# A change to a kernel

A Trainium2 kernel in Tile. Each change is traced through the code before it is run; then its result is given, and at the end why.

## The inputs

From the reference program:

~~~python
D_MODEL = 1024
BATCH = 1
SEQ = 2048
DEPTH = 1
CHUNK = 64
MIX_WIDTH = D_MODEL
POOL_WIDTH = MIX_WIDTH // 2
POOL_WINDOWS = (2, 4, 8, 16)
POOL_GROUPS = len(POOL_WINDOWS)
POOL_GROUP_DIM = POOL_WIDTH // POOL_GROUPS
DN_WIDTH = MIX_WIDTH - POOL_WIDTH
DN_HEADS = 4
DN_HEAD_DIM = DN_WIDTH // DN_HEADS
CONV_K = 4
IN_COLS = POOL_WIDTH + 4 * DN_WIDTH + 2 * DN_HEADS
MEM_LEN = 256
XA_HEADS = 4
XA_HEAD_DIM = D_MODEL // XA_HEADS
D_FF = 4 * D_MODEL
EPS = 1e-6
kernel_name = "hymba_pool_gdn_memxattn_layer"
_drawn_inputs = setup_inputs
def setup_inputs(seed: int = 0) -> dict:
    key = jax.random.key(seed)
    ks = jax.random.split(key, 24)
    def nrm(k, shape, scale):
        return jax.random.normal(k, shape, jnp.float32) * scale
    def gain(k, shape):
        return 1.0 + 0.05 * jax.random.normal(k, shape, jnp.float32)
    L = DEPTH
    return {
        "x": nrm(ks[0], (BATCH, SEQ, D_MODEL), 1.0),
        "mem": nrm(ks[1], (BATCH, MEM_LEN, D_MODEL), 1.0),
        "norm_mix_g": gain(ks[2], (L, D_MODEL)),
        "w_in": nrm(ks[3], (L, D_MODEL, IN_COLS), D_MODEL ** -0.5),
        "w_pool": nrm(ks[4], (L, POOL_GROUPS, POOL_GROUP_DIM, POOL_GROUP_DIM), POOL_GROUP_DIM ** -0.5),
        "pool_scale": gain(ks[5], (L, POOL_WIDTH)),
        "conv_w": nrm(ks[6], (L, CONV_K, 3 * DN_WIDTH), CONV_K ** -0.5),
        "a_log": jnp.log(jax.random.uniform(ks[7], (L, DN_HEADS), jnp.float32, 1.0, 16.0)),
        "dt_bias": 0.5 + 0.1 * jax.random.normal(ks[8], (L, DN_HEADS), jnp.float32),
        "dn_out_norm_g": gain(ks[9], (L, DN_HEAD_DIM)),
        "w_out": nrm(ks[10], (L, MIX_WIDTH, D_MODEL), MIX_WIDTH ** -0.5),
        "norm_xattn_g": gain(ks[11], (L, D_MODEL)),
        "mem_norm_g": gain(ks[12], (L, D_MODEL)),
        "w_xq": nrm(ks[13], (L, D_MODEL, D_MODEL), D_MODEL ** -0.5),
        "w_xk": nrm(ks[14], (L, D_MODEL, D_MODEL), D_MODEL ** -0.5),
        "w_xv": nrm(ks[15], (L, D_MODEL, D_MODEL), D_MODEL ** -0.5),
        "w_xo": nrm(ks[16], (L, D_MODEL, D_MODEL), D_MODEL ** -0.5),
        "norm_mlp_g": gain(ks[17], (L, D_MODEL)),
        "w_up": nrm(ks[18], (L, D_MODEL, D_FF), D_MODEL ** -0.5),
        "w_down": nrm(ks[19], (L, D_FF, D_MODEL), D_FF ** -0.5),
        "final_norm_g": gain(ks[20], (D_MODEL,)),
    }
def setup_inputs(seed=0):
    import zlib
    import numpy as np
    out = dict(_drawn_inputs(seed))
    spreads = {}
    factors = {'dt_bias': 8.0,
     'dn_out_norm_g': 3.243,
     'norm_xattn_g': 8.0,
     'mem_norm_g': 8.0,
     'norm_mlp_g': 6.526}
    for name, (base, spread) in spreads.items():
        noise = np.random.default_rng([zlib.crc32(name.encode()), seed]).standard_normal(out[name].shape)
        drawn = base * np.exp(spread * noise) if base else spread * noise
        out[name] = __import__('jax').numpy.asarray(drawn.astype(out[name].dtype))
    for name, factor in factors.items():
        out[name] = (out[name] * factor).astype(out[name].dtype)
    return out
~~~

## The kernel

This version passes the check below. Parts that the changes do not touch are left out, as marked.

~~~python
from contextlib import ExitStack
import concourse.bass as bass
import concourse.tile as tile
from concourse import bass_utils, mybir
from concourse.masks import make_identity
from concourse._compat import with_exitstack
F32 = mybir.dt.float32
F32R = mybir.dt.float32r
BF16 = mybir.dt.bfloat16
AF = mybir.ActivationFunctionType
ALU = mybir.AluOpType
P = 128
S = 2048
D = 1024
DFF = 4096
MEM = 256
H = 4
TB = 512
NB = S // TB
NT = TB // P
KC = D // P
EPS = 1e-6
WINDOWS = (2, 4, 8, 16)
C_U, C_Q, C_K, C_V, C_Z = 0, 512, 1024, 1536, 2048
SW = 1056
G1, K1, K2, Q1, V1, HN, VO, TS, ND, PD = 3, 3, 2, 4, 5, (17, 17, 17, 16), 4, 0, 3, 1
@with_exitstack
def hymba_layer(ctx: ExitStack, tc: tile.TileContext, x, mem, norm_mix_g, w_in, w_pool, pool_scale, conv_w,
                a_log, dt_bias, dn_out_norm_g, w_out, norm_xattn_g, mem_norm_g, w_xq, w_xk, w_xv, w_xo,
                norm_mlp_g, w_up, w_down, final_norm_g, out):
    nc = tc.nc
    x, mem, out = x[0], mem[0], out[0]
    w_in, w_pool, conv_w, w_out = w_in[0], w_pool[0], conv_w[0], w_out[0]
    w_xq, w_xk, w_xv, w_xo, w_up, w_down = w_xq[0], w_xk[0], w_xv[0], w_xo[0], w_up[0], w_down[0]
    const = ctx.enter_context(tc.tile_pool(name="const", bufs=1))
    wp = ctx.enter_context(tc.tile_pool(name="wp", bufs=3))
    sm = ctx.enter_context(tc.tile_pool(name="sm", bufs=2))
    dram = ctx.enter_context(tc.tile_pool(name="dram", bufs=1, space=bass.MemoryType.DRAM))
    ps_acc = ctx.enter_context(tc.tile_pool(name="ps_acc", bufs=4, space=bass.MemoryType.PSUM))
    ps_tr = ctx.enter_context(tc.tile_pool(name="ps_tr", bufs=2, space=bass.MemoryType.PSUM))
    ps_dl = ctx.enter_context(tc.tile_pool(name="ps_dl", bufs=2, space=bass.MemoryType.PSUM))
    yT_d = [dram.tile([D, TB], F32, tag=f"yT_d{i}", name=f"yT_d{i}") for i in range(NB)]
    wop_d = dram.tile([TB, D], F32, tag="wop_d", name="wop_d")
    wqk_d = dram.tile([D, D], F32, tag="wqk_d", name="wqk_d")
# ... lines 45 to 50 stand in the diff
        return ps_tr.tile([P, 512], F32, tag="tr", name=nm)
    def dl_tile(nm):
        return ps_dl.tile([P, 512], F32, tag="dl", name=nm)
    ident = const.tile([P, P], F32, tag="ident", name="ident")
    make_identity(nc, ident)
    ones = const.tile([P, P], F32, tag="ones", name="ones")
    nc.vector.memset(ones, 1.0)
    mhalf = const.tile([P, 16], F32, tag="mhalf", name="mhalf")
    nc.vector.memset(mhalf, -0.5)
    def wsplit(src, a, n, nm):
        raw = wp.tile([P, SW], F32, tag="w32", name=f"ws_{nm}")[:, :a * n]
        nc.sync.dma_start(raw.rearrange("p (a n) -> p a n", a=a), src)
        hi = wp.tile([P, SW], F32R, tag="whi", name=f"wh_{nm}")[:, :a * n]
        lo = wp.tile([P, SW], F32R, tag="wlo", name=f"wl_{nm}")[:, :a * n]
        split_ps(hi, lo, raw)
        return hi.rearrange("p (a n) -> p a n", a=a), lo.rearrange("p (a n) -> p a n", a=a)
    def split_ps(hi, lo, ps, gain=None):
        if gain is None:
            nc.scalar.copy(hi, ps)
            nc.vector.tensor_tensor(lo, ps, hi.bitcast(F32), ALU.subtract)
        else:
            nc.scalar.activation(hi, ps, AF.Copy, scale=gain)
            nc.vector.scalar_tensor_tensor(lo, ps, gain, hi.bitcast(F32), ALU.mult, ALU.subtract)
    def mm3(ps, lh, ll, rh, rl, first, last):
        nc.tensor.matmul(ps, lhsT=lh, rhs=rh, start=first, stop=False)
        nc.tensor.matmul(ps, lhsT=lh, rhs=rl, start=False, stop=False)
        nc.tensor.matmul(ps, lhsT=ll, rhs=rh, start=False, stop=last)
    def powmh(dst, src, add):
        nc.scalar.activation(dst, src, AF.Copy, bias=add)
        nc.gpsimd.tensor_tensor(dst, dst, mhalf[:, :dst.shape[-1]], ALU.pow)
    def rms_scale(dst, src, nm):
        ss = sm.tile([P, 1], F32, tag="ss", name=f"ss_{nm}", bufs=4)
        nc.scalar.activation(dst, src, AF.Square, scale=1.0 / 32, accum_out=ss)
        rs = sm.tile([P, 1], F32, tag="rs", name=f"rs_{nm}", bufs=4)
# ... lines 85 to 91 stand in the diff
    with ExitStack() as actx:
        dp = actx.enter_context(tc.tile_pool(name="dp", bufs=1))
        d2 = actx.enter_context(tc.tile_pool(name="d2", bufs=2))
        def transposed_operand(src_tiles, ntok, gain, nm):
            res = []
            per = 512 // ntok
            for d0 in range(0, KC, per):
                hi = hp.tile([P, 512], F32R, tag="hhi", name=f"hhi_{nm}_{d0}")
                lo = hp.tile([P, 512], F32R, tag="hlo", name=f"hlo_{nm}_{d0}")
                for dd in range(per):
                    d = d0 + dd
                    pt = tr_tile(f"ptr_{nm}_{d}")
                    for t, st in enumerate(src_tiles):
                        nc.tensor.transpose(pt[:, t * P:(t + 1) * P], st[:, d * P:(d + 1) * P], ident)
                    sl = slice(dd * ntok, (dd + 1) * ntok)
                    split_ps(hi[:, sl], lo[:, sl], pt[:, :ntok], gain[:, d:d + 1])
                    res.append((hi[:, sl], lo[:, sl]))
            return res
        threads = []
        def step():
            for th in list(threads):
                try:
                    next(th)
                except StopIteration:
                    threads.remove(th)
# ... lines 117 to 119 left out
        def hold(n):
            for _ in range(n):
                yield
        class Blk:
            pass
        def x_load(b):
            bk = Blk()
            bk.xts = []
            for t in range(NT):
                xt = xp.tile([P, D], F32, tag="xt", name=f"xt_{b}_{t}")
                nc.sync.dma_start(xt, x[b * TB + t * P:b * TB + (t + 1) * P, :])
                jk = d2.tile([P, D], BF16, tag="jk", name=f"jk_{b}_{t}", bufs=1)
                rs = rms_scale(jk, xt, f"x{b}_{t}")
# ... lines 133 to 139 stand in the diff
        nc.tensor.transpose(gps[:, :KC], gst, ident[:KC, :KC])
# ... lines 141 to 161 stand in the diff
        Dm = dp.tile([P, 16, P], F32, tag="Dm", name="Dm")
        nc.vector.memset(Dm, 0.0)
        halo = dp.tile([P, 12, 3], F32, tag="halo", name="halo")
        nc.vector.memset(halo, 0.0)
        uhalo = dp.tile([P, 4, 15], F32, tag="uhalo", name="uhalo")
        nc.vector.memset(uhalo, 0.0)
        VR = 77
        vec = const.tile([P, VR], F32, tag="vec", name="vec")
        g_xat, g_mem, g_mlp = vec[:, 0:8], vec[:, 8:16], vec[:, 16:24]
        g_psc, g_dn = vec[:, 24:28], vec[:, 28:29]
        g_cv = vec[:, 29:77].rearrange("p (j c) -> p j c", j=4)
# ... lines 173 to 179 stand in the diff
                r0 += n
            nc.sync.dma_start(vst[r0:r0 + 48, :], conv_w.rearrange("j (c p) -> (j c) p", p=P))
            nc.sync.dma_start(dtb, dt_bias.partition_broadcast(P))
            nc.sync.dma_start(nega, a_log.partition_broadcast(P))
            vps = tr_tile("vps")
            nc.tensor.transpose(vps[:, :VR], vst, ident[:VR, :VR])
            nc.vector.tensor_copy(vec, vps[:, :VR])
            nc.scalar.activation(nega, nega, AF.Exp)
            nc.vector.tensor_scalar_mul(nega, nega, -1.0)
        def proj_tm(b, bk, c0, n, done):
            if b == 0 and n == 264:
                ws = ws0
            else:
                ws = [wsplit(w_in_v[:, 4 * i:4 * i + 4, c0:c0 + n], 4, n, f"in{b}_{c0}_{i}") for i in range(2)]
            for t in range(NT):
                ps = acc_tile(f"ptm{b}_{c0}_{t}")
                for k in range(KC):
                    wh, wl = ws[k // 4]
                    mm3(ps[:, :n], bk.hn[k][0][:, t * P:(t + 1) * P], bk.hn[k][1][:, t * P:(t + 1) * P],
                        wh[:, k % 4, :], wl[:, k % 4, :], k == 0, k == KC - 1)
                done(t, ps)
                yield
        def proj_cm(b, bk, c0, done):
            for cc in range(0, 512, 256):
                ws = [wsplit(w_in_v[:, 4 * i:4 * i + 4, c0 + cc:c0 + cc + 256], 4, 256, f"in{b}_{c0 + cc}_{i}")
                      for i in range(2)]
                for c in range(2):
                    ps = acc_tile(f"pcm{b}_{c0 + cc}_{c}")
                    for k in range(KC):
                        wh, wl = ws[k // 4]
# ... lines 210 to 275 left out
            raw = cvp.tile([P, 527], F32, tag="raw", name=f"raw_{b}_{ch}")
# ... lines 277 to 466 left out
        def y_tile(b, bk, t):
# ... lines 468 to 485 left out
            py = tr_tile(f"py_{b}_{t}")
            for h in range(H):
                nc.tensor.transpose(py[:, h * P:(h + 1) * P], zt[t][:, h, :], ident)
            yst = d2.tile([P, H, P], F32, tag="wv", name=f"yst_{b}_{t}")
            nc.scalar.activation(yst, py.rearrange("p (h c) -> p h c", h=H), AF.Copy, scale=g_dn)
            nc.scalar.dma_start(yT_d[b][TB:D, t * P:(t + 1) * P].rearrange("(h p) s -> p h s", p=P), yst)
        def pool_group(b, g, ps):
            w = WINDOWS[g]
            raw = cvp.tile([P, 527], F32, tag="raw", name=f"rawu_{b}_{g}")
            nc.gpsimd.tensor_copy(raw[:, 0:15], uhalo[:, g, :])
            nc.scalar.copy(raw[:, 15:527], ps)
            if b < NB - 1:
                nc.gpsimd.tensor_copy(uhalo[:, g, :], raw[:, 512:527])
            cur, sh, off = raw, 1, 0
            while sh < w:
                nxt = cvp.tile([P, 527], F32, tag="cac" if sh in (1, 4) else "sT", name=f"pl_{b}_{g}_{sh}")
                off += sh
                nc.gpsimd.tensor_tensor(nxt[:, off:527], cur[:, off:527], cur[:, off - sh:527 - sh], ALU.add)
                cur, sh = nxt, sh * 2
            po = cvp.tile([P, 527], F32, tag="cac", name=f"po_{b}_{g}")
            nc.vector.scalar_tensor_tensor(po[:, 0:512], cur[:, 15:527], 1.0 / w, raw[:, 15:527],
                                           ALU.mult, ALU.subtract)
            if b == 0:
                nc.vector.tensor_tensor(po[:, 0:w], cur[:, 15:15 + w], invc[:, 0:w], ALU.mult)
                nc.vector.tensor_tensor(po[:, 0:w], po[:, 0:w], raw[:, 15:15 + w], ALU.subtract)
            nc.gpsimd.dma_start(yT_d[b][g * P:(g + 1) * P, :], po[:, 0:512])
        hcnt = [0]
        def ht(nm):
            hcnt[0] ^= 1
# ... lines 515 to 525 stand in the diff
            yield
            for g in range(4):
                wpT = nxt
                if g < 3:
                    nxt = transposed(g + 1)
                for hf in range(2):
                    wo = ht(f"wo_{g}_{hf}")
                    nc.sync.dma_start(wo, w_out[g * P:(g + 1) * P, hf * 512:(hf + 1) * 512])
                    wn = ht(f"wn_{g}_{hf}")
                    pw = acc_tile(f"pw_{g}_{hf}")
                    nc.tensor.matmul(pw, lhsT=wpT, rhs=wo, start=True, stop=True)
                    nc.scalar.copy(wn, pw)
                    nc.scalar.dma_start(wop_d[g * P:(g + 1) * P, hf * 512:(hf + 1) * 512], wn)
                yield
        def mem_proj(wsrc, dst, nm):
            mts = []
            for t in range(2):
                ss = sm.tile([P, 2], F32, tag="ss2", name=f"ss2_{nm}_{t}")
                halves = []
                for i in range(2):
                    mt = ht(f"mt_{nm}_{t}_{i}")
                    nc.sync.dma_start(mt, mem[t * P:(t + 1) * P, i * 512:(i + 1) * 512])
                    jk = d2.tile([P, 512], BF16, tag="jk", name=f"jkm_{nm}_{t}_{i}", bufs=1)
                    nc.scalar.activation(jk, mt, AF.Square, scale=1.0 / 32, accum_out=ss[:, i:i + 1])
                    halves.append(mt)
                rs = sm.tile([P, 1], F32, tag="rs", name=f"rsm_{nm}_{t}", bufs=4)
                nc.gpsimd.tensor_tensor(rs, ss[:, 0:1], ss[:, 1:2], ALU.add)
                powmh(rs, rs, EPS)
                for mt in halves:
                    nc.vector.tensor_scalar_mul(mt, mt, rs)
# ... lines 556 to 559 left out
                hi = hp.tile([P, 512], F32R, tag="hhi", name=f"mhi_{nm}_{d0}")
                lo = hp.tile([P, 512], F32R, tag="hlo", name=f"mlo_{nm}_{d0}")
# ... lines 562 to 591 left out
                hi = hp.tile([P, 512], F32R, tag="hhi", name=f"{nm}hi_{i}")
                lo = hp.tile([P, 512], F32R, tag="hlo", name=f"{nm}lo_{i}")
# ... lines 594 to 600 left out
            def prep(h):
                qs = []
                for i in range(4):
                    q_ = ht(f"wq_{h}_{i}").rearrange("p (k e) -> p k e", k=2)
                    nc.sync.dma_start(q_, wq_v[:, 2 * i:2 * i + 2, h * 256:(h + 1) * 256])
                    qs.append(q_)
                wqT = []
                for e in range(2):
                    hi = wp.tile([P, SW], F32R, tag="whi", name=f"wqh_{h}_{e}")
                    lo = wp.tile([P, SW], F32R, tag="wlo", name=f"wql_{h}_{e}")
                    for i in range(2):
                        pt = tr_tile(f"pwq_{h}_{e}_{i}")
                        for k in range(4):
                            nc.tensor.transpose(pt[:, k * P:(k + 1) * P],
                                                qs[2 * i + k // 2][:, k % 2, e * P:(e + 1) * P], ident)
                        split_ps(hi[:, i * 512:(i + 1) * 512], lo[:, i * 512:(i + 1) * 512], pt)
                    wqT.append((hi, lo))
                return wqT
# ... lines 619 to 651 left out
        for b in range(NB):
# ... lines 653 to 690 left out
            else:
# ... lines 692 to 694 left out
                opp = rctx.enter_context(tc.tile_pool(name="opp", bufs=8, side="right", reuse_waits="tile"))
        def op_tile(b, nm):
            pool = opp if b % 2 == 0 else hp
            return (pool.tile([P, TB], F32R, tag="hhi", name=f"{nm}h"),
                    pool.tile([P, TB], F32R, tag="hlo", name=f"{nm}l"))
        def gemm_tm(op, wsrc, nk, evac, nm, split_end=False):
            for hf in range(2):
                pss = [acc_tile(f"{nm}a{hf}_{t}") for t in range(NT)]
                def part(t, k2, wh, wl):
                    for kk in range(2):
                        k = k2 + kk
                        oh, ol = op[k]
                        mm3(pss[t], oh[:, t * P:(t + 1) * P], ol[:, t * P:(t + 1) * P], wh[:, kk, :], wl[:, kk, :],
                            k == 0, k == nk - 1)
                end = nk - 4 if split_end and hf == 1 else nk
                for k2 in range(0, end, 2):
                    wh, wl = wsplit(wsrc(k2, hf), 2, 512, f"{nm}{hf}_{k2}")
                    for t in range(NT):
                        part(t, k2, wh, wl)
                    yield
                ws = [wsplit(wsrc(k2, hf), 2, 512, f"{nm}{hf}_{k2}") for k2 in range(end, nk, 2)]
                for t in range(NT):
                    for i, (wh, wl) in enumerate(ws):
                        part(t, end + 2 * i, wh, wl)
                    evac(t, hf, pss[t])
        def row_pair(w):
            v = w.rearrange("(k p) c -> p k c", p=P)
            return lambda k2, hf: v[:, k2:k2 + 2, hf * 512:(hf + 1) * 512]
        def norm_T(b, gain, key):
            hs, nm = st[b]["h"], f"{key}{b}"
            ts = []
            for t in range(NT):
                hn_ = bp["tp"].tile([P, D], F32, tag="hn", name=f"hn{nm}_{t}", bufs=4)
                rs = rms_scale(hn_, hs[t], f"{nm}_{t}")
                nc.vector.tensor_scalar_mul(hn_, hs[t], rs)
                ts.append(hn_)
            res = st[b][key] = []
            yield from hold(ND)
            for d in range(KC):
                hi, lo = op_tile(b, f"{nm}_{d}")
                pt = tr_tile(f"pn{nm}_{d}")
                for t in range(NT):
                    nc.tensor.transpose(pt[:, t * P:(t + 1) * P], ts[t][:, d * P:(d + 1) * P], ident)
                split_ps(hi, lo, pt, gain[:, d:d + 1])
# ... lines 739 to 744 stand in the diff
        wqk_r, vwo_r, wdn_r = row_pair(wqk_d), row_pair(vwo_d), row_pair(w_down)
        wup_v = w_up.rearrange("(k p) c -> p k c", p=P)
        def stage_out(b):
            ops = []
            for k2 in range(0, KC, 2):
                for i in range(2):
# ... lines 751 to 757 stand in the diff
                    ops.append((hi, lo))
                yield
            def load_h():
                if "h" not in st[b]:
                    hs = [bp["hpl"].tile([P, D], F32, tag="h", name=f"h{b}_{t}") for t in range(NT)]
                    parts = ((nc.sync, 0, 512), (nc.gpsimd, 512, D)) if b == 0 else ((nc.gpsimd, 0, D),)
                    for eng, c0, c1 in parts:
                        for t in range(NT):
                            eng.dma_start(hs[t][:, c0:c1], x[b * TB + t * P:b * TB + (t + 1) * P, c0:c1])
                    st[b]["h"] = hs
                return st[b]["h"]
            if "hpl" in bp:
                load_h()
            def evac(t, hf, ps):
                hs = load_h()
                sl = slice(hf * 512, (hf + 1) * 512)
                nc.vector.tensor_tensor(hs[t][:, sl], ps, hs[t][:, sl], ALU.add)
# ... lines 775 to 789 stand in the diff
                nc.vector.tensor_reduce(mx, psv, mybir.AxisListType.X, ALU.max)
                nc.vector.tensor_scalar_mul(mx, mx, -0.0625)
                sx = sm.tile([P, 2], F32, tag="sx", name=f"sx{b}_{t}_{hf}", bufs=4)
                for i in range(2):
                    nc.scalar.activation(pr[:, i, :], psv[:, i, :], AF.Exp, bias=mx[:, i:i + 1],
                                         scale=0.0625, accum_out=sx[:, i:i + 1])
                nc.vector.reciprocal(sx, sx)
                for i in range(2):
                    nc.vector.tensor_scalar_mul(pr[:, i, :], pr[:, i, :], sx[:, i:i + 1])
            yield from gemm_tm(st[b]["q"], wqk_r, KC, evac, f"s{b}")
        def stage_pt(b):
            prs = st[b]["pr"]
            pT = st[b]["pT"] = []
            yield from hold(PD)
            for c in range(KC):
                hi, lo = op_tile(b, f"p{b}_{c}")
                pt = tr_tile(f"pp{b}_{c}")
                for t in range(NT):
                    nc.tensor.transpose(pt[:, t * P:(t + 1) * P],
                                        prs[c // 4][t][:, c // 2 % 2, c % 2 * P:c % 2 * P + P], ident)
                split_ps(hi, lo, pt)
                pT.append((hi, lo))
                if c % 2 == 1:
                    yield
        def stage_pv(b):
            hs = st[b]["h"]
            def evac(t, hf, ps):
# ... lines 817 to 875 stand in the diff
            if n >= VO:
                next(first)
        for _ in range(4):
            if threads:
                next(first)
                step()
                for _ in range(TS):
# ... lines 883 to 916 stand in the diff
_OUTS = [((1, S, D), 'float32')]
def kernel(**inputs):
    import numpy as _np
    import concourse.bacc as _bacc
    import concourse.tile as _tile
    from concourse import mybir as _mybir
    from concourse.bass_utils import run_bass_kernel_spmd as _run
    nc = _bacc.Bacc("TRN2", target_bir_lowering=False, num_devices=1)
    arrays, args = {}, []
    for name in _INS:
        a = _np.ascontiguousarray(inputs[name])
        arrays[f"in_{name}_dram"] = a
        args.append(nc.dram_tensor(f"in_{name}_dram", a.shape, _mybir.dt.from_np(a.dtype), kind="ExternalInput").ap())
    for i, (shape, dtype) in enumerate(_OUTS):
        dt = _mybir.dt.from_np(_np.dtype(dtype))
        args.append(nc.dram_tensor(f"out_{i}_dram", shape, dt, kind="ExternalOutput").ap())
# ... lines 933 to 937 left out
~~~

## The check

Each version is built for the chip and then run in the instruction-level simulator with its race detector on. The run must end, and the outputs must be finite and agree with the reference within bounds. A version can fail by a data race, a semaphore race, a deadlock, NaN or inf, wrong values, a read of memory that it has not written, or a refusal by the build. The simulator fills memory that was never written with NaN and refuses most reads of bytes that still belong to an earlier tile. Tile gives a tile its slot at its first write; tiles of one tag take their slots in the order in which the code first writes them, while other ready work may be reordered; a deadlock over slots is found when the kernel is built. The race detector takes semaphore waits and drains, with what follows from them, as order. Queue order serves between TensorE's matmuls and transposes, except in the row-tile case below; on another engine it does not order a compute instruction's write after an earlier compute instruction's read, whatever the distance. It also counts as data races, when nothing orders them, two engines on one PSUM bank and 32-partition quadrant, reads included; two matmuls from different row tiles of one tiling mode into one bank and quadrant; and two Pool instructions in which different Q7 cores both read or both write the same 16 partitions, the cores being counted from each operand's start partition. A wait on an engine's compute instruction covers its earlier compute instructions. Most reads of SBUF or PSUM bytes last written under another tensor's name are refused, padding included.

## Change 1, to the kernel above

~~~diff
--- before.py
+++ after.py
@@ -45,6 +45,10 @@
     vwo_d = dram.tile([D, D], F32, tag="vwo_d", name="vwo_d")
     kTm_d = dram.tile([D, MEM], F32, tag="kTm_d", name="kTm_d")
     vTm_d = dram.tile([D, MEM], F32, tag="vTm_d", name="vTm_d")
+    h_d = [dram.tile([TB, D], F32, tag=f"h_d{i}", name=f"h_d{i}") for i in range(NB)]
+    n3_d = [dram.tile([D, TB], F32, tag=f"n3_d{i}", name=f"n3_d{i}") for i in range(NB)]
+    nT_d = [dram.tile([7, 2, P, 2048], F32, tag=f"nT_d{i}", name=f"nT_d{i}") for i in range(NB // 2)]
+    wdT_d = [dram.tile([7, 2, P, 2048], F32, tag=f"wdT_d{i}", name=f"wdT_d{i}") for i in range(DFF // D)]
     def acc_tile(nm):
         return ps_acc.tile([P, 512], F32, tag="acc", name=nm)
     def tr_tile(nm):
@@ -85,7 +89,8 @@
         powmh(rs, ss, EPS)
         return rs
     w_in_v = w_in.rearrange("(k p) c -> p k c", p=P)
-    hp = ctx.enter_context(tc.tile_pool(name="hp", bufs=8, side="right"))
+    hctx = ctx.enter_context(ExitStack())
+    hp = hctx.enter_context(tc.tile_pool(name="hp", bufs=8, side="right"))
     rctx = ctx.enter_context(ExitStack())
     xp = rctx.enter_context(tc.tile_pool(name="xp", bufs=4, side="right"))
     cvp = rctx.enter_context(tc.tile_pool(name="cvp", bufs=2, side="right"))
@@ -133,7 +138,7 @@
                 nc.vector.tensor_scalar_mul(xt, xt, rs)
                 bk.xts.append(xt)
             return bk
-        gst = sm.tile([P, P], F32, tag="wpT", name="gst")[:KC, :]
+        gst = dp.tile([P, P], F32, tag="wpT", name="gst", bufs=2)[:KC, :]
         nc.scalar.dma_start(gst, norm_mix_g.rearrange("o (k p) -> (o k) p", p=P))
         nxt_blk = x_load(0)
         gps = tr_tile("gps")
@@ -141,21 +146,21 @@
         g_mix = const.tile([P, KC], F32, tag="g_mix", name="g_mix")
         nc.vector.tensor_copy(g_mix, gps[:, :KC])
         ws0 = [wsplit(w_in_v[:, 4 * i:4 * i + 4, C_Z + 256:C_Z + 520], 4, 264, f"in0_{C_Z + 256}_{i}") for i in range(2)]
-        inc4 = const.tile([P, H, P], F32, tag="inc4", name="inc4")
+        inc4 = dp.tile([P, H, P], F32, tag="inc4", name="inc4")
         nc.gpsimd.memset(inc4, 1.0)
         nc.gpsimd.affine_select(out=inc4, in_=inc4, pattern=[[0, H], [1, P]], base=0, channel_multiplier=-1,
                                 compare_op=ALU.is_ge, fill=0.0)
-        gt = const.tile([P, P], F32, tag="gt", name="gt")
+        gt = dp.tile([P, P], F32, tag="gt", name="gt")
         nc.gpsimd.memset(gt, 1.0)
         nc.gpsimd.affine_select(out=gt, in_=gt, pattern=[[-1, P]], base=-1, channel_multiplier=1,
                                 compare_op=ALU.is_ge, fill=0.0)
-        gtr = const.tile([P, P], F32R, tag="gtr", name="gtr")
+        gtr = dp.tile([P, P], F32R, tag="gtr", name="gtr")
         nc.gpsimd.tensor_copy(gtr, gt)
-        offm = const.tile([P, P], F32, tag="offm", name="offm")
+        offm = dp.tile([P, P], F32, tag="offm", name="offm")
         nc.vector.memset(offm, 1.0)
         for q4 in range(4):
             nc.vector.memset(offm[32 * q4:32 * q4 + 32, 32 * q4:32 * q4 + 32], 0.0)
-        invc = const.tile([P, 16], F32, tag="invc", name="invc")
+        invc = dp.tile([P, 16], F32, tag="invc", name="invc")
         for j in range(16):
             nc.vector.memset(invc[:, j:j + 1], 1.0 / (j + 1))
         Sst = dp.tile([P, H, P], F32, tag="Sst", name="Sst")
@@ -173,7 +178,7 @@
         dtb = const.tile([P, H], F32, tag="dtb", name="dtb")
         nega = const.tile([P, H], F32, tag="nega", name="nega")
         def load_consts():
-            vst = sm.tile([P, P], F32, tag="wpl", name="vst")[:VR, :]
+            vst = dp.tile([P, P], F32, tag="wpl", name="vst", bufs=2)[:VR, :]
             r0 = 0
             for src, n in ((norm_xattn_g, 8), (mem_norm_g, 8), (norm_mlp_g, 8), (pool_scale, 4), (dn_out_norm_g, 1)):
                 nc.sync.dma_start(vst[r0:r0 + n, :], src.rearrange("o (k p) -> (o k) p", p=P))
@@ -515,11 +520,11 @@
             return hp.tile([P, 512], F32, tag="hhi" if hcnt[0] else "hlo", name=nm)
         def w_pool_out():
             def transposed(g):
-                wpl = sm.tile([P, P], F32, tag="wpl", name=f"wpl_{g}")
+                wpl = dp.tile([P, P], F32, tag="wpl", name=f"wpl_{g}", bufs=2)
                 nc.sync.dma_start(wpl, w_pool[g])
                 pwt = tr_tile(f"pwt_{g}")
                 nc.tensor.transpose(pwt[:, :P], wpl, ident)
-                wpT = sm.tile([P, P], F32, tag="wpT", name=f"wpT_{g}")
+                wpT = dp.tile([P, P], F32, tag="wpT", name=f"wpT_{g}", bufs=2)
                 nc.scalar.activation(wpT, pwt[:, :P], AF.Copy, scale=g_psc[:, g:g + 1])
                 return wpT
             nxt = transposed(0)
@@ -739,6 +744,50 @@
                 res.append((hi, lo))
                 if d % 2 == 1:
                     yield
+        def norm_raw(b):
+            hs, nm = st[b]["h"], f"m{b}"
+            ts = []
+            for t in range(NT):
+                hn_ = bp["tp"].tile([P, D], F32, tag="hn", name=f"hn{nm}_{t}", bufs=4)
+                rs = rms_scale(hn_, hs[t], f"{nm}_{t}")
+                nc.vector.tensor_scalar_mul(hn_, hs[t], rs)
+                ts.append(hn_)
+                nc.sync.dma_start(h_d[b][t * P:(t + 1) * P, :], hs[t])
+            yield from hold(ND)
+            pool = opp if b % 2 == 0 else hp
+            for d in range(KC):
+                pt = tr_tile(f"pn{nm}_{d}")
+                for t in range(NT):
+                    nc.tensor.transpose(pt[:, t * P:(t + 1) * P], ts[t][:, d * P:(d + 1) * P], ident)
+                nr = pool.tile([P, TB], F32, tag="hhi" if d % 2 else "hlo", name=f"nr{b}_{d}")
+                nc.scalar.activation(nr, pt, AF.Copy, scale=g_mlp[:, d:d + 1])
+                nc.sync.dma_start(n3_d[b][d * P:(d + 1) * P, :], nr)
+                if d % 2 == 1:
+                    yield
+        def combos(srcs, dst, nm):
+            for c in range(4):
+                y11, y12, y21, y22 = [bp["prp"].tile([P, TB], F32, tag="pw", name=f"pw_{nm}_{c}_{i}", bufs=7)
+                                      for i in range(4)]
+                for t_, (kh, nh) in ((y11, (0, 0)), (y12, (0, 1)), (y21, (1, 0)), (y22, (1, 1))):
+                    nc.sync.dma_start(t_, srcs(kh * 4 + c, nh))
+                t1, t2, t4 = [bp["prp"].tile([P, TB], F32, tag="pw", name=f"pt_{nm}_{c}_{i}", bufs=7) for i in range(3)]
+                nc.gpsimd.tensor_tensor(t1, y12, y11, ALU.subtract)
+                nc.gpsimd.tensor_tensor(t2, y22, t1, ALU.subtract)
+                nc.gpsimd.tensor_tensor(t4, y21, t2, ALU.subtract)
+                nc.gpsimd.tensor_tensor(y12, y22, y12, ALU.subtract)
+                sl = slice(c % 2 * TB, c % 2 * TB + TB)
+                sh = slice(1024 + c % 2 * TB, 1024 + c % 2 * TB + TB)
+                for j, t_ in ((1, y11), (2, y21), (3, y22), (5, t1), (6, t2), (7, y12), (4, t4)):
+                    hi = bp["prp"].tile([P, TB], F32R, tag="ph", name=f"ph_{nm}_{c}_{j}", bufs=3)
+                    nc.scalar.copy(hi, t_)
+                    nc.vector.tensor_tensor(t_, t_, hi.bitcast(F32), ALU.subtract)
+                    nc.sync.dma_start(dst[j - 1, c // 2, :, sl], hi.bitcast(F32))
+                    nc.sync.dma_start(dst[j - 1, c // 2, :, sh], t_)
+                yield
+        def combos_n3(sb):
+            return combos(lambda k, nh: n3_d[2 * sb + nh][k * P:(k + 1) * P, :], nT_d[sb], f"n{sb}")
+        def combos_wd(g):
+            return combos(lambda k, nh: w_down[g * D + k * P:g * D + (k + 1) * P, nh * TB:(nh + 1) * TB], wdT_d[g], f"w{g}")
         st = [dict() for _ in range(NB)]
         bp = {}
         wop_v, wor_v = row_pair(wop_d), row_pair(w_out)
@@ -751,7 +800,7 @@
                     if b == 0:
                         raw = ht(f"ys_{b}_{k2 + i}")
                     else:
-                        raw = bp["apl"].tile([P, TB], F32, tag="hi", name=f"ys_{b}_{k2 + i}")
+                        raw = bp["apl"].tile([P, TB], F32, tag="lo" if b % 2 else "hi", name=f"ys_{b}_{k2 + i}")
                     (nc.gpsimd if b == 0 else nc.sync).dma_start(raw, yT_d[b][(k2 + i) * P:(k2 + i + 1) * P, :])
                     hi, lo = op_tile(b, f"y{b}_{k2 + i}")
                     split_ps(hi, lo, raw)
@@ -775,15 +824,9 @@
             yield from gemm_tm(ops, lambda k2, hf: wop_v(k2, hf) if k2 < 4 else wor_v(k2, hf), KC, evac, f"o{b}")
         def stage_sc(b):
             prs = st[b]["pr"] = [[None] * NT for _ in range(2)]
-            whole = [None] * NT
             def evac(t, hf, ps):
                 psv = ps.rearrange("p (h m) -> p h m", h=2)
-                if b < 2:
-                    pr = bp["apl"].tile([P, TB], F32, tag="lo" if b else "hi", name=f"pr{b}_{t}_{hf}")
-                else:
-                    if hf == 0:
-                        whole[t] = bp["tp"].tile([P, D], F32, tag="hn", name=f"pr{b}_{t}", bufs=4)
-                    pr = whole[t][:, hf * TB:(hf + 1) * TB]
+                pr = bp["apl"].tile([P, TB], F32, tag="lo" if b % 2 else "hi", name=f"pr{b}_{t}_{hf}")
                 pr = pr.rearrange("p (h m) -> p h m", h=2)
                 prs[hf][t] = pr
                 mx = sm.tile([P, 2], F32, tag="mx", name=f"mx{b}_{t}_{hf}", bufs=4)
@@ -817,59 +860,6 @@
                 sl = slice(hf * 512, (hf + 1) * 512)
                 nc.vector.tensor_tensor(hs[t][:, sl], ps, hs[t][:, sl], ALU.add)
             yield from gemm_tm(st[b]["pT"], vwo_r, KC, evac, f"v{b}")
-        def stage_mlp(b, qt):
-            n3, hs = st[b]["m"], st[b]["h"]
-            aT = []
-            for f2 in range(qt * 8, qt * 8 + 8, 2):
-                ws = [wsplit(wup_v[:, 4 * i:4 * i + 4, f2 * P:(f2 + 2) * P], 4, 256, f"up{b}_{f2}_{i}") for i in range(2)]
-                for ff in range(2):
-                    ps = dl_tile(f"pup{b}_{f2}_{ff}")
-                    for k in range(KC):
-                        wh, wl = ws[k // 4]
-                        mm3(ps, wh[:, k % 4, ff * P:(ff + 1) * P], wl[:, k % 4, ff * P:(ff + 1) * P],
-                            n3[k][0], n3[k][1], k == 0, k == KC - 1)
-                    r_ = bp["tp"].tile([P, TB], F32, tag="r", name=f"r{b}_{f2}_{ff}")
-                    nc.scalar.activation(r_, ps, AF.Relu)
-                    nc.vector.tensor_tensor(r_, r_, r_, ALU.mult)
-                    hi = bp["apl"].tile([P, TB], F32R, tag="hi", name=f"ah{b}_{f2}_{ff}")
-                    lo = bp["apl"].tile([P, TB], F32R, tag="lo", name=f"al{b}_{f2}_{ff}")
-                    split_ps(hi, lo, r_)
-                    aT.append((hi, lo))
-                    yield
-            def evac(t, hf, ps):
-                sl = slice(hf * 512, (hf + 1) * 512)
-                nc.vector.tensor_tensor(hs[t][:, sl], ps, hs[t][:, sl], ALU.add)
-            half = [None] * NT
-            def finish(t):
-                ss, o_ = half[t]
-                rows = out[b * TB + t * P:b * TB + (t + 1) * P, :]
-                nc.scalar.activation(o_[:, :512], o_[:, :512], AF.Copy, scale=ss)
-                nc.sync.dma_start(rows[:, :512], o_[:, :512])
-                nc.vector.scalar_tensor_tensor(o_[:, 512:], hs[t][:, 512:], ss, gfin[:, 512:], ALU.mult, ALU.mult)
-                nc.sync.dma_start(rows[:, 512:], o_[:, 512:])
-            def fin_evac(t, hf, ps):
-                evac(t, hf, ps)
-                sl = slice(hf * 512, (hf + 1) * 512)
-                if hf == 0:
-                    o_ = bp["tp"].tile([P, D], F32, tag="hn", name=f"of{b}_{t}", bufs=4)
-                    s0 = sm.tile([P, 1], F32, tag="fs", name=f"fs{b}_{t}", bufs=4)
-                    nc.scalar.activation(o_[:, 512:], hs[t][:, sl], AF.Square, scale=1.0 / 32, accum_out=s0)
-                    nc.gpsimd.tensor_scalar_add(s0, s0, EPS)
-                    nc.vector.tensor_tensor(o_[:, sl], hs[t][:, sl], gfin[:, sl], ALU.mult)
-                    half[t] = (s0, o_)
-                    return
-                s0, o_ = half[t]
-                ss = sm.tile([P, 1], F32, tag="ss", name=f"fr{b}_{t}", bufs=4)
-                nc.scalar.activation(o_[:, sl], hs[t][:, sl], AF.Square, scale=1.0 / 32, accum_out=ss)
-                nc.vector.tensor_tensor(ss, ss, s0, ALU.add)
-                nc.gpsimd.tensor_tensor(ss, ss, mhalf[:, :1], ALU.pow)
-                half[t] = (ss, o_)
-                if t > 0:
-                    finish(t - 1)
-                if t == NT - 1:
-                    finish(t)
-            yield from gemm_tm(aT, lambda k2, hf: wdn_r(qt * 8 + k2, hf), 8, fin_evac if qt == 3 else evac, f"d{b}_{qt}",
-                               split_end=b == NB - 1 and qt == 3)
         first = stage_out(0)
         for n, _ in enumerate(mem_vo()):
             step()
@@ -883,34 +873,188 @@
                     step()
         while threads:
             step()
-    for nm, nb_ in (("hpl", 8), ("tp", 2), ("apl", 10), ("gfp", 1)):
-        bp[nm] = ctx.enter_context(tc.tile_pool(name=nm, bufs=nb_, reuse_waits="tile"))
-    def run(main, side=iter(())):
+    bp["hpl"] = ctx.enter_context(tc.tile_pool(name="hpl", bufs=8, reuse_waits="tile"))
+    bctx = ctx.enter_context(ExitStack())
+    for nm, nb_ in (("tp", 4), ("apl", 8), ("prp", 7)):
+        bp[nm] = bctx.enter_context(tc.tile_pool(name=nm, bufs=nb_, reuse_waits="tile"))
+    def run(main, *sides):
         for _ in main:
-            next(side, None)
-        for _ in side:
-            pass
-    gfin = bp["gfp"].tile([P, D], F32, tag="gfin", name="gfin")
-    nc.gpsimd.dma_start(gfin, final_norm_g.partition_broadcast(P))
+            for sd in sides:
+                next(sd, None)
+        for sd in sides[:1]:
+            for _ in sd:
+                pass
+    def chain_of(*gens):
+        for g_ in gens:
+            yield from g_
+    bg = chain_of(combos_wd(0), combos_wd(1), combos_n3(0), combos_wd(2), combos_wd(3))
+    def slow():
+        while True:
+            for _ in range(3):
+                yield
+            next(bg, None)
+    bgs = slow()
     run(first)
-    run(stage_out(1), norm_T(0, g_xat, "q"))
-    run(stage_sc(0), norm_T(1, g_xat, "q"))
-    run(stage_sc(1), stage_pt(0))
-    run(stage_pv(0), stage_pt(1))
-    run(stage_pv(1), norm_T(0, g_mlp, "m"))
-    for b in range(NB):
-        nb = b + 1 if b + 1 < NB else None
-        mid = nb and b > 0
-        run(stage_mlp(b, 0))
-        if mid:
-            run(stage_out(nb))
-        run(stage_mlp(b, 1), norm_T(nb, g_xat, "q") if mid else iter(()))
-        if mid:
-            run(stage_sc(nb))
-        run(stage_mlp(b, 2), stage_pt(nb) if mid else iter(()))
-        if mid:
-            run(stage_pv(nb))
-        run(stage_mlp(b, 3), norm_T(nb, g_mlp, "m") if nb else iter(()))
+    run(stage_out(1), norm_T(0, g_xat, "q"), bgs)
+    run(stage_sc(0), norm_T(1, g_xat, "q"), bgs)
+    run(stage_sc(1), stage_pt(0), bgs)
+    run(stage_pv(0), stage_pt(1), bgs)
+    run(stage_pv(1), norm_raw(0), bgs)
+    run(stage_out(2), norm_raw(1), bgs)
+    run(stage_out(3), norm_T(2, g_xat, "q"), bgs)
+    run(stage_sc(2), norm_T(3, g_xat, "q"), bgs)
+    run(stage_sc(3), stage_pt(2), bgs)
+    run(stage_pv(2), stage_pt(3), bgs)
+    run(stage_pv(3), norm_raw(2), bgs)
+    for _ in bg:
+        pass
+    for _ in norm_raw(3):
+        pass
+    for _ in combos_n3(1):
+        pass
+    bctx.close()
+    rctx.close()
+    hctx.close()
+    ap_ = ctx.enter_context(tc.tile_pool(name="ap", bufs=10, reuse_waits="tile"))
+    wx = ctx.enter_context(tc.tile_pool(name="wx", bufs=3, reuse_waits="tile"))
+    gfp = ctx.enter_context(tc.tile_pool(name="gfp", bufs=1, reuse_waits="tile"))
+    win = [ctx.enter_context(tc.tile_pool(name=f"win{i}", bufs=2, side="right", reuse_waits="tile")) for i in range(2)]
+    gfin = gfp.tile([P, D], F32, tag="gfin", name="gfin")
+    nc.sync.dma_start(gfin, final_norm_g.partition_broadcast(P))
+    ORDER = (1, 2, 6, 7, 5, 4, 3)
+    steps = [(sb, g, kind, j) for sb in range(NB // 2) for g in range(DFF // D) for kind in ("u", "d") for j in ORDER]
+    mac = {}
+    def macro(n):
+        return mac.setdefault(steps[n][:3], {})
+    def wtile(pool, tag, nm, dt=F32, **kw):
+        return pool.tile([P, 1024], dt, tag=tag, name=nm, **kw)
+    nraw = [0]
+    def loads(n):
+        sb, g, kind, j = steps[n]
+        m, nm = macro(n), f"{n}"
+        if kind == "u" and j in (1, 2, 6):
+            for q in {1: ("11",), 2: ("12",), 6: ("21", "22")}[j]:
+                k0, f0 = (4 if q[1] == "2" else 0), g * D + (TB if q[0] == "2" else 0)
+                m[q] = []
+                for i in range(2):
+                    tag = ("w32", "whi", "wlo", "wx")[nraw[0] % 4]
+                    nraw[0] += 1
+                    t_ = (wx if tag == "wx" else wp).tile([P, SW if tag != "wx" else 1024], F32, tag=tag,
+                                                         name=f"x{q}_{nm}_{i}")[:, :1024]
+                    nc.sync.dma_start(t_.rearrange("p (k f) -> p k f", k=2), wup_v[:, k0 + 2 * i:k0 + 2 * i + 2, f0:f0 + TB])
+                    m[q].append(t_)
+        src = nT_d[sb] if kind == "u" else wdT_d[g]
+        T = m.setdefault("T", {})[j] = []
+        for i in range(2):
+            th = wtile(win[n % 2], "th", f"th_{nm}_{i}", F32R)
+            tl = wtile(win[n % 2], "tl", f"tl_{nm}_{i}", F32R)
+            nc.sync.dma_start(th.bitcast(F32), src[j - 1, i, :, :1024])
+            nc.sync.dma_start(tl.bitcast(F32), src[j - 1, i, :, 1024:])
+            T.append((th, tl))
+    def prep(n):
+        sb, g, kind, j = steps[n]
+        m, nm = macro(n), f"{n}"
+        if kind == "d" and j == 1:
+            up = mac[(sb, g, "u")]
+            m["11"], m["12"], m["21"], m["22"] = up["c11"], up["c21"], up["c12"], up["c22"]
+        eng = nc.gpsimd if kind == "u" else nc.vector
+        if j == 6:
+            m["N"] = []
+            for i in range(2):
+                if kind == "u":
+                    n_ = wx.tile([P, 1024], F32, tag="wn", name=f"n_{nm}_{i}", bufs=2)
+                else:
+                    n_ = wtile(ap_, "a", f"n_{nm}_{i}")
+                m["N"].append(n_)
+                eng.tensor_tensor(n_, m["21"][i], m["22"][i], ALU.add)
+            for i in range(2):
+                eng.tensor_tensor(m["21"][i], m["11"][i], m["21"][i], ALU.subtract)
+                eng.tensor_tensor(m["11"][i], m["N"][i], m["11"][i], ALU.subtract)
+        if j == 7:
+            for i in range(2):
+                eng.tensor_tensor(m["12"][i], m["12"][i], m["11"][i], ALU.subtract)
+        raw = m[{1: "11", 2: "12", 6: "11", 7: "21", 5: "N", 4: "22", 3: "12"}[j]]
+        S = m.setdefault("S", {})[j] = []
+        for i in range(2):
+            sh = wtile(win[n % 2], "sh", f"sh_{nm}_{i}", F32R)
+            sl = wtile(win[n % 2], "sl", f"sl_{nm}_{i}", F32R)
+            split_ps(sh, sl, raw[i])
+            S.append((sh, sl))
+    def h_load(sb):
+        hs = []
+        for b in (2 * sb, 2 * sb + 1):
+            for t in range(NT):
+                h_ = bp["hpl"].tile([P, D], F32, tag="h", name=f"hm{b}_{t}")
+                nc.sync.dma_start(h_, h_d[b][t * P:(t + 1) * P, :])
+                hs.append(h_)
+        return hs
+    def finish(sb, t, h_):
+        jk = gfp.tile([P, D], BF16, tag="fj", name=f"fj{sb}_{t}")
+        rs = rms_scale(jk, h_, f"f{sb}_{t}")
+        nc.vector.scalar_tensor_tensor(h_, h_, rs, gfin, ALU.mult, ALU.mult)
+        nc.sync.dma_start(out[sb * D + t * P:sb * D + (t + 1) * P, :], h_)
+    hcur = [None]
+    def matmuls(n):
+        sb, g, kind, j = steps[n]
+        m, nm = macro(n), f"{n}"
+        if kind == "d" and g == 0 and j == 1:
+            hcur[0] = h_load(sb)
+        S, T = m["S"].pop(j), m["T"].pop(j)
+        alpha = j in (1, 6, 7, 4)
+        key = "A" if alpha else "B"
+        first = j in (1, 2, 5)
+        last = j in (4, 2, 3)
+        if first:
+            if alpha:
+                m[key] = [acc_tile(f"A{nm}_{t}") for t in range(4)]
+            else:
+                m[key] = [(tr_tile if t < 2 else dl_tile)(f"B{nm}_{t}") for t in range(4)]
+        for t in range(4):
+            ps = m[key][t]
+            for c in range(4):
+                sh, sl = S[c // 2]
+                th, tl = T[c // 2]
+                a0, b0 = c % 2 * TB + t * P, c % 2 * TB
+                for i_, (l_, r_) in enumerate(((sh, th), (sh, tl), (sl, th))):
+                    nc.tensor.matmul(ps, lhsT=l_[:, a0:a0 + P], rhs=r_[:, b0:b0 + TB],
+                                     start=first and c == 0 and i_ == 0, stop=last and c == 3 and i_ == 2,
+                                     skip_group_check=True)
+            (evac_up if kind == "u" else evac_down)(n, j, t, ps)
+    def evac_up(n, j, t, ps):
+        m, nm = macro(n), f"{n}"
+        q = {1: "c11", 2: "c11", 6: "c12", 7: "c22", 5: "c22", 4: "c21", 3: "c12"}[j]
+        if t == 0 and q not in m:
+            m[q] = [wtile(ap_, "a", f"{q}_{nm}_{i}") for i in range(2)]
+        whole = m[q][t // 2]
+        o_ = whole[:, t % 2 * TB:t % 2 * TB + TB]
+        if j in (1, 6, 7):
+            nc.scalar.copy(o_, ps)
+        elif j == 4:
+            nc.scalar.activation(o_, ps, AF.Relu)
+            if t % 2 == 1:
+                nc.vector.tensor_tensor(whole, whole, whole, ALU.mult)
+        else:
+            nc.vector.tensor_tensor(o_, ps, o_, ALU.add)
+            if t % 2 == 1:
+                nc.vector.scalar_tensor_tensor(whole, whole, 0.0, whole, ALU.max, ALU.mult)
+    def evac_down(n, j, t, ps):
+        sb, g, kind, _ = steps[n]
+        hs = hcur[0]
+        r, c0 = {1: (0, 0), 2: (0, 0), 6: (0, 1), 7: (4, 1), 5: (4, 1), 4: (4, 0), 3: (0, 1)}[j]
+        h_ = hs[r + t]
+        sl = slice(c0 * TB, c0 * TB + TB)
+        nc.vector.tensor_tensor(h_[:, sl], ps, h_[:, sl], ALU.add)
+        if g == DFF // D - 1 and j in (4, 3):
+            finish(sb, r + t, h_)
+    loads(0)
+    loads(1)
+    prep(0)
+    for n in range(len(steps)):
+        if n + 2 < len(steps):
+            loads(n + 2)
+        if n + 1 < len(steps):
+            prep(n + 1)
+        matmuls(n)
 _INS = ['x', 'mem', 'norm_mix_g', 'w_in', 'w_pool', 'pool_scale', 'conv_w', 'a_log', 'dt_bias', 'dn_out_norm_g',
         'w_out', 'norm_xattn_g', 'mem_norm_g', 'w_xq', 'w_xk', 'w_xv', 'w_xo', 'norm_mlp_g', 'w_up', 'w_down',
         'final_norm_g']
~~~

### Trace

1. The diff, hunk by hunk.
 - DRAM tiles `h_d`, `n3_d`, `nT_d`, `wdT_d` are added.
 - `hp` moves into `hctx`.
 - `gst`, `vst`, `wpl`, `wpT`, `inc4`, `gt`, `gtr`, `offm`, `invc` move from `const`/`sm` to `dp`.
 - `norm_raw`, `combos`, `combos_n3` and `combos_wd` are added, with pool `prp` (`pw` 7, `ph` 3).
 - The `ys` tag alternates by parity; `stage_sc` always takes `pr` from `apl`.
 - `stage_mlp` goes away.
 - `run` takes several sides; a background chain `bg` is paced by `slow`.
 - Pools are closed, and `ap`, `wx`, `gfp`, `win0`, `win1` are opened.
 - A seven-product block multiplication replaces the MLP, with `acc` banks as A and `tr`/`dl` banks as B.

2. Space. The moves from `const` (2048+512+512+512+64 = 3648 B) and `sm` (2x2x512 = 2048 B) to `dp` leave the first phase unchanged. In the middle phase the old pools took 32768 + 16384 + 4096 + 40960 + 4096 = 98304 B. The new ones take 32768 + 16384 + 32768 + 20480 = 102400 B, which is 4096 more, while `const` and `sm` lost 5824 (the moved 5696, and 4 x 32 = 128 for the tag `fs`, which goes away with `stage_mlp`). Net -1728 B, so it fits where the old one did. In the last phase, `wp` 38016 + `hpl` 32768 + `ap` 40960 + `wx` 20480 + `gfp` 6144 + `win` 65536 = 203904 B. The middle phase has 38016 + 65536 + 102400 = 205952 B beside the same `const` and `sm`. Closed.

3. Algebra. `t1 = B12-B11`, `t2 = B22-t1`, `t4 = B21-t2`, and `y12` becomes `B22-B12`. In `prep`, N = A21+A22, "21" = A11-A21, "11" = N-A11, "12" = A12-"11". Key A accumulates P1, then P6, P7, P4 (`start` only at j=1); key B holds P2, then P5+P3. So C11 = P1+P2, C12 = P1+P6+P5+P3, C22 = P1+P6+P7+P5, and C21 = P1+P6+P7+P4 with the sign carried in `t4`. These are right. For "d" the map `c11, c21, c12, c22` is the transposed block order, as `lhsT` needs. Closed.

4. Is the activation complete when the down step reads it? `prep` for d j=1 is traced before the matmuls of u j=3, but it splits only c11, finished at u j=2. c21 is finished at u j=4 and read at d j=2. c12 is read at d j=6, whose `prep` follows u j=3. Closed.

5. Slots of `win`. `loads(n + 2)` asks for `win[n % 2]`, both of whose `th` slots step n holds, and it is traced before `matmuls(n)`. Is that a cycle? `matmuls(n)` needs only `S` and `T` of step n, written earlier, and banks whose last readers come earlier. Other ready work may pass the waiting load, so the slots come free. `ap` holds 8 outputs and 2 N tiles, exactly 10; all are read for the last time before the next "u" writes. `hpl`: h0 is released after `norm_raw(0)`, drained before `stage_out(2)` loads h2; h1 likewise before h3. Closed.

6. Now the background chain. `bg = chain_of(combos_wd(0), combos_wd(1), combos_n3(0), combos_wd(2), combos_wd(3))`. Each `combos` yields once per `c`, four times. So the first four `next(bg)` run wd0, the next four wd1, and the ninth runs `combos_n3(0)` with c = 0.
 `slow` yields three times, then calls `next(bg, None)`. Its calls 1, 2, 3 do nothing; call 4 makes the first `next(bg)`, call 7 the second, call 3k+1 the k-th. The ninth is call 28.

7. Who writes what `combos_n3(0)` reads? It issues `nc.sync.dma_start(t_, srcs(kh * 4 + c, nh))` from `n3_d[0]` and `n3_d[1]`. The only writer is `nc.sync.dma_start(n3_d[b][d * P:(d + 1) * P, :], nr)` in `norm_raw(b)`. The question is whether `norm_raw(0)` and `norm_raw(1)` are traced before call 28.
 `run` calls each side once per yield of the main generator, and only `sides[:1]` is drained afterwards; `bgs` is second. `gemm_tm` with nk = 8 and no `split_end` has `end = 8`, so four yields per `hf`, eight in all. `stage_out` adds one yield per `k2`, four more, so 12.
 - `run(first)`: no side.
 - `run(stage_out(1), ..., bgs)`: calls 1 to 12.
 - `run(stage_sc(0), ...)`: 13 to 20.
 - `run(stage_sc(1), ...)`: 21 to 28.
 - `run(stage_pv(0), ...)`: 29 to 36.
 - `run(stage_pv(1), norm_raw(0), bgs)`: 37 to 44.
 - `run(stage_out(2), norm_raw(1), bgs)`: 45 to 56.
 Call 28 falls on the last yield of `stage_sc(1)`. `norm_raw(0)` first runs beside call 37 and `norm_raw(1)` beside call 45.

8. Could a miscount save it? The nearest safe point is after `norm_raw(1)` has stored its rows, about call 50 or later. The ninth `next(bg)` would have to come more than 20 calls later. The remaining n3 trips c = 1, 2, 3 fall on calls 31, 34, 37, all before `norm_raw(1)` starts. An unseen yield would add calls and only bring the read earlier. The yields of `stage_out`, `stage_sc` and `gemm_tm` stand in printed lines.

9. Can dependency tracking repair this? Dependencies follow the order of tracing. A read traced before the write has no producer to wait for; the later write is instead ordered after the read. So `y11` from `n3_d[0]`, rows 0 to 127, is loaded from DRAM bytes never written, and so is `y12` from `n3_d[1]`. The simulator holds NaN there. `t1`, `t2`, `t4` and `nT_d[0]` would carry it into every up-projection of tokens 0 to 1023.

10. The other operands. The Pool instructions of `combos` and the "u" `prep` use SBUF only, as the Trainium skill's PSUM page demands of GpSimd. The evacuations run on ScalarE and VectorE. `nT_d[1]` is sound, because `combos_n3(1)` is drained after `norm_raw(3)`. `wdT_d` reads inputs only.

11. Weighing. The algebra, the slots and the space close. The early `combos_n3(0)` is fixed by Python's generator order, so it holds on every schedule. Its first symptom is a DMA reading DRAM that nothing has written; NaN in the output would be the later face of the same fault. The forecast is a read of unwritten memory, with some chance that it shows as NaN or as a build error over a tile without a writer.

Verdict before the run: it reads memory that it has not written, or goes out of bounds (chance of passing: 4 in 100).

### Result

The version produced NaN or inf.

~~~text
NonfiniteError: n3_d0_88 has 65536 nan elements, 100%
~~~

## Trying a fix

Steps 6, 7 and 9 found this fault. The 65536 NaN elements named under `n3_d0_88` are the 128 by 512 elements that `y11` loads from `n3_d[0]`. A repair must trace `combos_n3(0)` after both norms' stores; putting it last in `bg` does so.

~~~diff
--- before.py
+++ after.py
@@ -888,5 +888,5 @@
         for g_ in gens:
             yield from g_
-    bg = chain_of(combos_wd(0), combos_wd(1), combos_n3(0), combos_wd(2), combos_wd(3))
+    bg = chain_of(combos_wd(0), combos_wd(1), combos_wd(2), combos_wd(3), combos_n3(0))
     def slow():
         while True:
~~~

Sixteen `combos_wd` trips come first, so `combos_n3(0)` starts at call 52. `norm_raw(1)` starts at call 45, holds three calls and traces its last stores at call 51, ahead of `bgs` in each round. The margin is narrow but fixed by generator order. Space and tile counts stay the same. The remaining risk is a fault in the never-reached last phase, such as a race or wrong values; its algebra and slots appear sound. Chance of passing: 80 in 100.

The patched version passed the check.

The run confirms that the new order and the phases behind it pass the check; the patched version was not run on a chip. The patch cures the fault. It gives up tracing `combos_n3(0)` before `combos_wd(2)` and `combos_wd(3)`; it could also be drained beside `combos_n3(1)`. "that `y11` loads" is likely, not proven: `y21`, from rows 512 to 639 of `n3_d[0]`, has the same size.

## Why change 1 failed

Tile's dependencies follow traced accesses, so a read traced before its producer gets no wait for it; the rule is Tile's own. Before the change the normed operand never went through DRAM: `norm_T(0, g_mlp, "m")` was drained before `stage_mlp` read `st[b]["m"]`. A chip would be harmed: the DMA would load old DRAM bytes, and `nT_d[0]` would be built from them (not run).

The trace in hindsight. The forecast was right about the cause, and step 7 decided it. Recounted, its 12, 20, 28, 36, 44 and 56 hold, as do step 8's trips at 31, 34 and 37.

Step 11 and the verdict ranked the symptom wrongly: they put the failure for a read of unwritten memory first and NaN second, and the check reported NaN, on `n3_d0` itself. Whether NaN would later have reached an output was not seen, because the run stopped there. The doubt about a build error is settled, since the run reached the NaN check. The build also settled that the slots of step 5 make no deadlock, since that is found when the kernel is built. Steps 3 and 4, on the algebra and the order of the activation, were not tested by this failure; the pass of the patched version agrees with them.

To carry over. When a background generator chain is paced beside staged work, count on which call each read is traced and compare it with the call that traces the last store of the bytes it reads, because Tile gives a read traced before the write nothing to wait for.
